# A change to a kernel

A Trainium2 kernel in Tile. Each change is traced through the code before it is run; then its result is given, and at the end why.

## The inputs

From the reference program:

~~~python
D_MODEL = 1024
BATCH = 1
SEQ = 512
DEPTH = 1
PLE_DIM = 256
D_POOL = 512
POOL_WINDOWS = (2, 4, 8, 16)
N_POOL_GROUPS = len(POOL_WINDOWS)
POOL_GROUP = D_POOL // N_POOL_GROUPS
D_ATTN = D_MODEL - D_POOL
N_HEADS = 8
HEAD_DIM = D_ATTN // N_HEADS
MOBA_BLOCK = 256
MOBA_TOPK = 3
Q_CHUNK = 32
NUM_BUCKETS = 32
MAX_DISTANCE = 128
D_FF = 2816
CONV_WIDTH = 3
EPS = 1e-6
D_IN = D_POOL + 3 * D_ATTN
kernel_name = "hybrid_pool_moba_convffn_block"
_drawn_inputs = setup_inputs
def setup_inputs(seed: int = 0) -> dict:
    key = jax.random.key(seed)
    ks = jax.random.split(key, 20)
    f32 = jnp.float32
    nrm = lambda k, shape, s: jax.random.normal(k, shape, f32) * s
    gain = lambda k: 1.0 + nrm(k, (DEPTH, D_MODEL), 0.05)
    return {
        "x": nrm(ks[0], (BATCH, SEQ, D_MODEL), 1.0),
        "p": nrm(ks[1], (DEPTH, BATCH, SEQ, PLE_DIM), 1.0),
        "rel_bias": nrm(ks[2], (NUM_BUCKETS, N_HEADS), 0.5),
        "g_mix_pre": gain(ks[3]),
        "g_mix_post": gain(ks[4]),
        "g_ffn_pre": gain(ks[5]),
        "g_ffn_post": gain(ks[6]),
        "w_in": nrm(ks[7], (DEPTH, D_MODEL, D_IN), D_MODEL ** -0.5),
        "w_pool": nrm(ks[8], (DEPTH, N_POOL_GROUPS, POOL_GROUP, POOL_GROUP), POOL_GROUP ** -0.5),
        "pool_scale": 1.0 + nrm(ks[9], (DEPTH, D_POOL), 0.1),
        "w_out": nrm(ks[10], (DEPTH, D_MODEL, D_MODEL), D_MODEL ** -0.5),
        "w_up": nrm(ks[11], (DEPTH, D_MODEL, 2 * D_FF), D_MODEL ** -0.5),
        "conv_w": nrm(ks[12], (DEPTH, CONV_WIDTH, D_FF), CONV_WIDTH ** -0.5),
        "conv_b": nrm(ks[13], (DEPTH, D_FF), 0.02),
        "w_down": nrm(ks[14], (DEPTH, D_FF, D_MODEL), D_FF ** -0.5),
        "w_ple": nrm(ks[15], (DEPTH, PLE_DIM, D_MODEL), PLE_DIM ** -0.5),
        "w_ple_gate": nrm(ks[16], (DEPTH, D_MODEL, D_MODEL), D_MODEL ** -0.5),
    }
def setup_inputs(seed=0):
    import zlib
    import numpy as np
    out = dict(_drawn_inputs(seed))
    spreads = {}
    factors = {'conv_b': 5.198}
    for name, (base, spread) in spreads.items():
        noise = np.random.default_rng([zlib.crc32(name.encode()), seed]).standard_normal(out[name].shape)
        drawn = base * np.exp(spread * noise) if base else spread * noise
        out[name] = __import__('jax').numpy.asarray(drawn.astype(out[name].dtype))
    for name, factor in factors.items():
        out[name] = (out[name] * factor).astype(out[name].dtype)
    return out
~~~

## The kernel

This version passes the check below.

~~~python
import math
from contextlib import ExitStack
import numpy as np
import concourse.bass as bass
import concourse.tile as tile
from concourse import mybir
from concourse._compat import with_exitstack
from concourse.masks import make_identity
F32 = mybir.dt.float32
F32R = mybir.dt.float32r
AF = mybir.ActivationFunctionType
ALU = mybir.AluOpType
PSUM = bass.MemoryType.PSUM
DRAM = bass.MemoryType.DRAM
P = 128
S = 512
D = 1024
NT = S // P
KD = D // P
PLE = 256
H = 8
DH = 64
FF = 2816
NF = FF // P
EPS = 1e-6
VW = 640
MASKED = 3.0e38
GELU_C = math.sqrt(2.0 / math.pi)
GELU_A = 0.044715
class _Weights:
    RAW, PAIRS = 2, 6
    def __init__(self, nc, pool):
        self.nc, self.pool = nc, pool
        self.chunks, self.raw, self.pairs = [], {}, {}
        self.loaded = self.split = self.used = 0
    def cols(self, w, col):
        self.chunks.append((w[:, col:col + 256].rearrange("(k p) c -> p k c", p=P), 2))
    def rows(self, w, k0, n, col, width):
        src = w[k0 * P:(k0 + n) * P, col:col + width]
        self.chunks.append((src.rearrange("(k p) c -> p k c", p=P), 1))
    def load(self, between=None):
        c = self.loaded
        src, _ = self.chunks[c]
        raw = self.pool.tile([P, 2048], F32, tag="raw", name=f"raw{c}", bufs=self.RAW)
        self.raw[c] = raw.rearrange("p (a b) -> p a b", a=src.shape[1])
        n = 2 if c < 2 else 1
        step = src.shape[1] // n
        for i in range(n):
            part = slice(i * step, (i + 1) * step)
            self.nc.sync.dma_start(self.raw[c][:, part, :], src[:, part, :])
            if between is not None:
                between(i)
        self.loaded += 1
    def ahead(self, n):
        while self.split < min(self.used + n, 2 * len(self.chunks)):
            c, s = divmod(self.split, 2)
            while self.loaded <= c:
                self.load()
            raw, axis = self.raw[c], self.chunks[c][1]
            half = raw.shape[axis] // 2
            part = slice(s * half, (s + 1) * half)
            view = raw[:, part, :] if axis == 1 else raw[:, :, part]
            pair = []
            for kind in "hl":
                t = self.pool.tile([P, 1024], F32R, tag="w" + kind, name=f"w{kind}{self.split}", bufs=self.PAIRS)
                pair.append(t.rearrange("p (a b) -> p a b", a=view.shape[1]))
            self.nc.scalar.copy(pair[0], view)
            self.nc.vector.tensor_sub(pair[1], view, pair[0].bitcast(F32))
            self.pairs[self.split] = pair
            self.split += 1
            if s == 1:
                del self.raw[c]
                while self.loaded < min(c + 1 + self.RAW, len(self.chunks)):
                    self.load()
    def take(self):
        self.ahead(1)
        self.used += 1
        return self.pairs.pop(self.used - 1)
@with_exitstack
def hybrid_layer(ctx, tc, x, p, rel_bias, g_mix_pre, g_mix_post, g_ffn_pre, g_ffn_post, w_in, w_pool,
                 pool_scale, w_out, w_up, conv_w, conv_b, w_down, w_ple, w_ple_gate, onehot, out):
    nc = tc.nc
    act, dve, pool, pe, sp = nc.scalar, nc.vector, nc.gpsimd, nc.tensor, nc.sync
    const = ctx.enter_context(tc.tile_pool(name="const", bufs=1))
    small = ctx.enter_context(tc.tile_pool(name="small", bufs=6))
    keep = ctx.enter_context(tc.tile_pool(name="keep", bufs=1))
    wts = ctx.enter_context(tc.tile_pool(name="wts", bufs=1))
    psum = ctx.enter_context(tc.tile_pool(name="psum", bufs=1, space=PSUM))
    dram = ctx.enter_context(tc.tile_pool(name="dram", bufs=1, space=DRAM))
    banks = {"mm": 2, "s": 3, "pt": 3}
    def bank(name, tag="mm"):
        return psum.tile([P, 512], F32, tag=tag, name=name, bufs=banks[tag])
    W = _Weights(nc, wts)
    for k0 in (0, 4):
        W.rows(w_in, k0, 4, 1536, 512)
    W.cols(w_in, 512)
    W.cols(w_in, 1024)
    W.cols(w_in, 0)
    W.cols(w_in, 768)
    W.cols(w_in, 1280)
    W.cols(w_in, 256)
    for n in range(2):
        for k0 in (0, 4):
            W.rows(w_out, k0, 4, 512 * n, 512)
    for fb in range(NF // 2):
        W.cols(w_up, 256 * fb)
        W.cols(w_up, FF + 256 * fb)
        if fb == 0:
            W.rows(w_ple, 0, 2, 0, D)
    for _ in range(2):
        for fb in range(NF // 2):
            W.rows(w_down, 2 * fb, 2, 0, D)
    for n in range(2):
        for k0 in (0, 4):
            W.rows(w_ple_gate, k0, 4, 512 * n, 512)
    def mm3(o, st, mv, first, last):
        pe.matmul(o, st[1], mv[0], start=first, stop=False)
        pe.matmul(o, st[0], mv[1], start=False, stop=False)
        pe.matmul(o, st[0], mv[0], start=False, stop=last)
    def split(pair, src):
        act.copy(pair[0], src)
        dve.tensor_sub(pair[1], src, pair[0].bitcast(F32))
    ident = const.tile([P, P], F32, name="ident")
    make_identity(nc, ident)
    cols = const.tile([P, 4 * NF + 4], F32, name="cols")
    cw = cols[:, :4 * NF].rearrange("p (w f) -> p w f", w=4)
    pscale = cols[:, 4 * NF:]
    mhalf = const.tile([P, 1], F32, name="mhalf")
    pool.memset(mhalf, -0.5)
    def gains(pl, g, name):
        t = pl.tile([P, D], F32, name=name)
        pool.dma_start(t, bass.AP(tensor=g.tensor, offset=g.offset, ap=[[0, P], [1, D]]))
        return t
    def mean_square(src, junk, name):
        ms = small.tile([P, 1], F32, tag="ms", name=name)
        act.activation(junk, src, AF.Square, scale=D ** -0.5, accum_out=ms)
        return ms
    def rstd_of(ms, name, add=EPS):
        r = small.tile([P, 1], F32, tag="rstd", name=name)
        pool.tensor_scalar(r, ms, add, None, op0=ALU.add)
        pool.tensor_tensor(out=r, in0=r, in1=mhalf, op=ALU.pow)
        return r
    hT = [keep.tile([P, NT, KD, P], F32R, name=f"hT{i}") for i in range(2)]
    def put_transposed(t, src, tag):
        for c in range(2):
            ps = bank(f"tr{t}_{c}", tag)
            for k in range(4):
                pe.transpose(ps[:, k * P:(k + 1) * P], src[:, (4 * c + k) * P:(4 * c + k + 1) * P], ident)
            split([q[:, t, 4 * c:4 * c + 4] for q in hT], ps.rearrange("p (k q) -> p k q", k=4))
    def h_moving(k, half=None):
        part = slice(0, NT) if half is None else slice(2 * half, 2 * half + 2)
        return [q[:, part, k, :] for q in hT]
    def h_stationary(t, k):
        return [q[:, t, k, :] for q in hT]
    def token_product(o, t, subs, ks, first, last, st):
        for k in ks:
            mm3(o, st(t, k), [q[:, k % 2, :] for q in subs[k // 2]], first and k == ks[0], last and k == ks[-1])
    ph1 = ExitStack()
    yt_pool = ph1.enter_context(tc.tile_pool(name="yt", bufs=1, side="right"))
    yT = [yt_pool.tile([P, KD, S], F32R, name=f"yT{i}") for i in range(2)]
    at = ExitStack()
    ap_ = at.enter_context(tc.tile_pool(name="attn", bufs=1, reuse_waits="tile"))
    V = ap_.tile([P, NT, H // 2, 2, 2, DH], F32R, name="V")
    early_ctx = ExitStack()
    early = early_ctx.enter_context(tc.tile_pool(name="early", bufs=1))
    ones = early.tile([1, P], F32, name="ones")
    pool.memset(ones, 1.0)
    g_row = early.tile([1, D], F32, name="g_row")
    xs = [early.tile([P, D], F32, name=f"xa{t}") for t in range(NT)]
    def load_x(t):
        sp.dma_start(xs[t], x[t * P:(t + 1) * P, :])
    sp.dma_start(g_row, bass.AP(tensor=g_mix_pre.tensor, offset=g_mix_pre.offset, ap=[[0, 1], [1, D]]))
    load_x(0)
    W.load(lambda i: load_x(1) if i == 1 else None)
    W.load(lambda i: load_x(2) if i == 1 else None)
    load_x(3)
    oh = early.tile([32, VW], F32, name="oh")
    pool.dma_start(oh, onehot)
    rb = early.tile([32, H], F32, name="rb")
    pool.dma_start(rb, rel_bias)
    W.load()
    rows = early.tile([4 * NF + 4, P], F32, name="rows")
    sp.dma_start(rows[:3 * NF], conv_w.rearrange("w (f p) -> (w f) p", p=P))
    sp.dma_start(rows[3 * NF:4 * NF], conv_b.rearrange("(f p) -> f p", p=P))
    sp.dma_start(rows[4 * NF:], pool_scale.rearrange("(g p) -> g p", p=P))
    idle = bank("idle", "mm")
    def busy(n):
        for _ in range(n):
            pe.transpose(idle[:, :P], ident, ident)
    busy(8)
    g_ps = [bank(f"g_pre{c}", "s") for c in range(2)]
    for c in range(2):
        pe.matmul(g_ps[c], ones, g_row[:, c * 512:(c + 1) * 512], start=True, stop=True)
    busy(5)
    hn = {}
    def first_norm(t):
        hn[t] = early.tile([P, D], F32, tag="hn", name=f"hn{t}", bufs=2)
        r = rstd_of(mean_square(xs[t], hn[t], f"msx{t}"), f"rx{t}")
        for c in range(2):
            part = slice(c * 512, (c + 1) * 512)
            dve.scalar_tensor_tensor(hn[t][:, part], xs[t][:, part], r, g_ps[c], op0=ALU.mult, op1=ALU.mult)
    vps = {}
    def keep_values(t):
        v = vps[t].rearrange("p (g e d) -> p g e d", e=2, d=DH)
        for e in range(2):
            split((V[:, t, :, e, e, :], V[:, t, :, e, 1 - e, :]), v[:, :, e, :])
    def value_part(t, ks, first, last):
        if first:
            vps[t] = bank(f"v{t}")
        token_product(vps[t], t, vsub, ks, first, last, h_stationary)
    vsub = []
    first_norm(0)
    W.ahead(1)
    put_transposed(0, hn[0], "pt")
    vb = early.tile([H, VW], F32, name="vb")
    vb_ps = [bank("vb0", "s"), bank("vb1", "pt")]
    for c in range(2):
        pe.matmul(vb_ps[c][:H, :VW // 2], rb, oh[:, c * VW // 2:(c + 1) * VW // 2], start=True, stop=True)
    W.ahead(2)
    first_norm(1)
    vsub += [W.take() for _ in range(2)]
    value_part(0, range(4), True, False)
    vsub += [W.take() for _ in range(2)]
    first_norm(2)
    put_transposed(1, hn[1], "pt")
    for c in range(2):
        act.mul(vb[:, c * VW // 2:(c + 1) * VW // 2], vb_ps[c][:H, :VW // 2], -1.0)
    pool.memset(vb[:, S:], MASKED)
    value_part(0, range(4, KD), False, True)
    first_norm(3)
    put_transposed(2, hn[2], "pt")
    keep_values(0)
    value_part(1, range(KD), True, True)
    scr = dram.tile([H, P, VW], F32, name="scr")
    sp.dma_start(scr, vb[:, None, :].to_broadcast([H, P, VW]))
    T = {}
    def load_bias(hp):
        T[hp] = ap_.tile([P, 2, S], F32, tag="T", name=f"T{hp}", bufs=2)
        sp.dma_start(T[hp], bass.AP(tensor=scr.tensor, offset=scr.offset + 2 * hp * P * VW + 127,
                                    ap=[[VW - 1, P], [P * VW, 2], [1, S]]))
    load_bias(0)
    load_bias(1)
    put_transposed(3, hn[3], "pt")
    ps = bank("rows", "pt")
    pe.transpose(ps[:, :4 * NF + 4], rows, ident[:4 * NF + 4, :4 * NF + 4])
    act.copy(cols, ps[:, :4 * NF + 4])
    W.ahead(2)
    keep_values(1)
    value_part(2, range(KD), True, True)
    keep_values(2)
    value_part(3, range(KD), True, True)
    keep_values(3)
    early_ctx.close()
    ap2 = at.enter_context(tc.tile_pool(name="attn2", bufs=1, reuse_waits="tile"))
    wpool = ap2.tile([P, S], F32, tag="t", name="wpool", bufs=1).rearrange("p (g d) -> p g d", g=4)
    sp.dma_start(wpool, w_pool.rearrange("g c d -> c g d"))
    wp = [ap2.tile([P, 4, P], F32R, name=f"wp{i}") for i in range(2)]
    inv_count = ap2.tile([P, 16], F32, name="inv_count")
    pool.iota(inv_count, pattern=[[1, 16]], base=1, channel_multiplier=0, allow_small_or_imprecise_dtypes=True)
    dve.reciprocal(inv_count, inv_count)
    ub = [ap2.tile([P, 16 + S], F32, name=f"u{i}") for i in range(3)]
    for u in ub:
        pool.memset(u[:, :16], 0.0)
    def project(name, tag="mm", n=3):
        w = W.take()
        ps = bank(name, tag)
        for k in range(KD):
            mm3(ps, [q[:, k, :] for q in w], h_moving(k), k == 0, k == KD - 1)
        W.ahead(n)
        return ps
    Q, KH, KL, L = {}, {}, {}, {}
    halves = (slice(0, DH), slice(DH, P))
    def query(hp):
        ps = project(f"q{hp}")
        for e in range(2):
            h, own = 2 * hp + e, halves[e]
            Q[h] = ap2.tile([P, S], F32R, tag=f"Q{e}", name=f"Q{h}", bufs=2)
            act.mul(Q[h][own, :], ps[own, :], -(DH ** -0.5))
            dve.scalar_tensor_tensor(Q[h][halves[1 - e], :], ps[own, :], -(DH ** -0.5), Q[h][own, :].bitcast(F32),
                                     op0=ALU.mult, op1=ALU.subtract)
    def key(hp):
        ps = project(f"k{hp}")
        KL[hp] = ap2.tile([P, S], F32R, tag="KL", name=f"KL{hp}", bufs=2)
        for e in range(2):
            h, own = 2 * hp + e, halves[e]
            KH[h] = ap2.tile([P, S], F32R, tag=f"KH{e}", name=f"KH{h}", bufs=2)
            act.copy(KH[h][own, :], ps[own, :])
            act.copy(KH[h][halves[1 - e], :], ps[own, :])
            dve.tensor_sub(KL[hp][own, :], ps[own, :], KH[h][own, :].bitcast(F32))
    place = {3: (0, 0, 768), 2: (1, 0, 384), 1: (2, 0, 128), 0: (2, 256, 0)}
    def scores(h):
        hp, e = divmod(h, 2)
        own = halves[e]
        bk = [bank(f"s{h}_{b}", "s") for b in range(3)]
        for i, (b, c, _) in place.items():
            q, n = slice(i * P, (i + 1) * P), max(i + 1, 2) * P
            pe.matmul(bk[b][:, c:c + n], Q[h][:, q], KH[h][:, :n], start=True, stop=False)
            pe.matmul(bk[b][:, c:c + n], Q[h][own, q], KL[hp][own, :n], start=False, stop=True)
        L[h] = ap2.tile([P, 1280], F32, tag="L", name=f"L{h}", bufs=1)
        m = small.tile([P, 12], F32, tag="m", name=f"m{h}", bufs=2)
        for i, (b, c, o) in place.items():
            n = (i + 1) * P
            l = L[h][:, o:o + n]
            dve.tensor_tensor_reduce(out=l, in0=bk[b][:, c:c + n], in1=T[hp][:, e, S - n:], scale=1.0, scalar=MASKED,
                                     op0=ALU.add, op1=ALU.min, accum_out=m[:, i:i + 1])
            act.activation(l, l, AF.Exp, bias=m[:, i:i + 1], scale=-1.0, accum_out=m[:, 4 + i:5 + i])
        if e and hp < 2:
            load_bias(hp + 2)
        dve.reciprocal(m[:, 8:], m[:, 4:8])
        for i, (b, c, o) in place.items():
            l = L[h][:, o:o + (i + 1) * P]
            dve.tensor_scalar_mul(l, l, m[:, 8 + i:9 + i])
    PT = [ap2.tile([P, 1408], F32R, name=f"PT{i}") for i in range(2)]
    pool.memset(ub[0], 0.0)
    for q in PT:
        act.copy(q[:, :P], ub[0][:, :P])
    groups = (((0, 0), (0, 1), (0, 2), (0, 3)), ((1, 1), (1, 2), (1, 3)), ((2, 2), (2, 3), (3, 3)))
    def transposes(h):
        at_ = P
        for b, blocks in enumerate(groups):
            ps = bank(f"pt{h}_{b}", "pt")
            for c, (j, i) in enumerate(blocks):
                o = place[i][2] + j * P
                pe.transpose(ps[:, c * P:(c + 1) * P], L[h][:, o:o + P], ident)
            n = len(blocks) * P
            split([q[:, at_:at_ + n] for q in PT], ps[:, :n])
            at_ += n
    def moving(q, j):
        if j < 3:
            o = (P, P + 512, P + 896)[j]
            return q[:, o:o + (NT - j) * P]
        return q.rearrange("p (a b) -> p a b", b=P)[:, 0::10, :]
    def values(h):
        hp, e = divmod(h, 2)
        ps = bank(f"o{h}")
        for j in range(NT):
            o = ps[:, min(j, 2) * P:]
            if j == 3:
                o = o.rearrange("p (a b) -> p a b", b=P)
            w = V[:, j, hp, e].rearrange("p a d -> p (a d)")
            for c in (1, 0):
                pe.matmul(o, w, moving(PT[c], j), start=j == 0 and c == 1, stop=j == NT - 1 and c == 0)
        rows = slice(e * DH, (e + 1) * DH)
        other = slice((1 - e) * DH, (2 - e) * DH)
        hi, lo = (q[rows, 4 + hp, :] for q in yT)
        t = ap2.tile([P, S], F32, tag="t", name=f"t{h}", bufs=1)
        act.copy(t[rows, :], ps[other, :])
        act.copy(hi, ps[rows, :])
        dve.tensor_sub(ps[rows, :], ps[rows, :], hi.bitcast(F32))
        dve.tensor_add(lo, ps[rows, :], t[rows, :])
    pooled = {}
    def pool_in(g):
        w = 2 << g
        ps = project(f"u{g}", n=4 if g == 3 else 3)
        act.copy(ub[0][:, 16:], ps)
        src = ub[0]
        for lvl in range(g + 1):
            nxt = ub[1 + lvl % 2]
            pool.tensor_tensor(out=nxt[:, 16:], in0=src[:, 16:], in1=src[:, 16 - (1 << lvl):16 + S - (1 << lvl)],
                               op=ALU.add)
            src = nxt
        pool.tensor_tensor(out=src[:, 16:16 + w], in0=src[:, 16:16 + w], in1=inv_count[:, :w], op=ALU.mult)
        pool.tensor_scalar(src[:, 16 + w:], src[:, 16 + w:], 1.0 / w, None, op0=ALU.mult)
        pooled[g] = ap2.tile([P, S], F32, tag="pd", name=f"pd{g}", bufs=1)
        pool.tensor_tensor(out=pooled[g], in0=src[:, 16:], in1=ub[0][:, 16:], op=ALU.subtract)
    def pool_mid(g):
        src = pooled[g]
        pooled[g] = [ap2.tile([P, S], F32R, tag=f"p{i}", name=f"p{i}_{g}", bufs=1) for i in range(2)]
        split(pooled[g], src)
    def pool_out(g, tag="mm"):
        mp = bank(f"mix{g}", tag)
        mm3(mp, [q[:, g, :] for q in wp], pooled[g], True, True)
        act.mul(yT[0][:, g, :], mp, pscale[:, g:g + 1])
        dve.scalar_tensor_tensor(yT[1][:, g, :], mp, pscale[:, g:g + 1], yT[0][:, g, :].bitcast(F32),
                                 op0=ALU.mult, op1=ALU.subtract)
    def y_stationary(t, k):
        return [q[:, k, t * P:(t + 1) * P] for q in yT]
    yb = {}
    part = (4, 5, 0, 1, 6)
    query(0)
    query(1)
    key(0)
    key(1)
    split(wp, wpool)
    scores(0)
    fills = {0: [lambda: pool_in(0)], 1: [lambda: pool_in(1)],
             2: [lambda: query(2), lambda: pool_out(0)],
             3: [lambda: query(3), lambda: key(2), lambda: pool_out(1)],
             4: [lambda: key(3)], 5: [lambda: pool_in(2)],
             6: [lambda: pool_in(3)]}
    after = {0: lambda: pool_mid(0), 1: lambda: pool_mid(1), 5: lambda: pool_mid(2)}
    wo = []
    def out_part(t, n, ks, first, last):
        if not wo:
            wo.extend(W.take() for _ in range(4))
        if first:
            yb[t, n] = bank(f"y{t}_{n}", "mm" if t == 0 else "s")
        token_product(yb[t, n], t, wo, ks, first, last, y_stationary)
    fills[7] = [lambda: out_part(0, 0, part, True, False)]
    for h in range(H):
        for f in fills[h]:
            f()
        if h:
            values(h - 1)
            if h - 1 in after:
                after[h - 1]()
        transposes(h)
        if h < H - 1:
            scores(h + 1)
    out_part(1, 0, part, True, False)
    pool_out(2, "pt")
    values(H - 1)
    pool_mid(3)
    out_part(2, 0, part, True, False)
    pool_out(3, "pt")
    out_part(3, 0, part, True, False)
    at.close()
    res = ctx.enter_context(tc.tile_pool(name="res", bufs=1, reuse_waits="tile"))
    X = [res.tile([P, D], F32, name=f"x{t}") for t in range(NT)]
    E = res.tile([P, NT, D], F32, name="ple")
    op_ = ph1.enter_context(tc.tile_pool(name="outp", bufs=1, side="right", reuse_waits="tile"))
    g_post = gains(op_, g_mix_post, "g_mix_post")
    g_pre = gains(op_, g_ffn_pre, "g_ffn_pre")
    for t in range(NT):
        pool.dma_start(X[t], x[t * P:(t + 1) * P, :])
    pT = [res.tile([P, 2, S], F32R, name=f"pT{i}") for i in range(2)]
    pin = op_.tile([P, NT, PLE], F32, name="pin")
    pool.dma_start(pin, p.rearrange("(t q) c -> q t c", q=P))
    ya = [op_.tile([P, D], F32, tag="ya", name=f"ya{t}", bufs=4) for t in range(NT)]
    s0 = []
    for t in range(NT):
        out_part(t, 0, (2, 3, 7), False, True)
        if t == NT - 1:
            wo = [W.take() for _ in range(4)]
            W.ahead(1)
        junk = op_.tile([P, D], F32, tag="hn", name=f"junk{t}", bufs=2)
        ms = mean_square(yb[t, 0], junk[:, :512], f"msy{t}_0")
        s = op_.tile([P, 1], F32, tag="s0", name=f"s0_{t}", bufs=NT)
        pool.tensor_scalar(s, ms, EPS, None, op0=ALU.add)
        s0.append(s)
        dve.tensor_mul(ya[t][:, :512], yb[t, 0], g_post[:, :512])
        if t < NT - 1:
            W.ahead(2)
    def second_norm(t, n=0):
        hn = op_.tile([P, D], F32, tag="hn", name=f"h2n{t}", bufs=2)
        ms = mean_square(yb[t, 1], hn[:, :512], f"msy{t}_1")
        dve.tensor_mul(ya[t][:, 512:], yb[t, 1], g_post[:, 512:])
        r = rstd_of(ms, f"ry{t}", s0[t])
        dve.scalar_tensor_tensor(X[t], ya[t], r, X[t], op0=ALU.mult, op1=ALU.add)
        if t:
            put_transposed(t - 1, h2[t - 1], "pt")
        ms = mean_square(X[t], hn, f"msh{t}")
        dve.tensor_mul(ya[t], X[t], g_pre)
        r = rstd_of(ms, f"rh{t}")
        W.ahead(n)
        dve.tensor_scalar_mul(hn, ya[t], r)
        h2.append(hn)
    h2 = []
    low, high = range(4), range(4, KD)
    first = []
    def up_half(i, half):
        w, ps = first[i]
        for k in range(KD):
            mm3(ps[:, half * 256:(half + 1) * 256], [q[:, k, :] for q in w], h_moving(k, half), k == 0, k == KD - 1)
    def up_part(i):
        first.append((W.take(), bank(f"up{i}", "mm" if i < 2 else "s")))
        up_half(i, 0)
    out_part(0, 1, range(KD), True, True)
    for k in range(2):
        ps = bank(f"trp{k}", "pt")
        for t in range(NT):
            pe.transpose(ps[:, t * P:(t + 1) * P], pin[:, t, k * P:(k + 1) * P], ident)
        split([q[:, k, :] for q in pT], ps)
    W.ahead(2)
    second_norm(0)
    out_part(1, 1, range(KD), True, True)
    out_part(2, 1, low, True, False)
    second_norm(1)
    out_part(2, 1, high, False, True)
    out_part(3, 1, low, True, False)
    second_norm(2)
    out_part(3, 1, high, False, True)
    W.ahead(3)
    up_part(0)
    second_norm(3, 3)
    up_part(1)
    up_part(2)
    put_transposed(3, h2[3], "pt")
    W.ahead(2)
    up_part(3)
    c_ = {}
    def gate_post(f, pg):
        c0 = cp.tile([P, S], F32, tag="c0", name=f"c0_{f}", bufs=3)
        act.activation(c0, pg, AF.Identity, bias=cw[:, 3, f:f + 1], scale=cw[:, 2, f:f + 1])
        dve.scalar_tensor_tensor(c0[:, 1:], pg[:, :S - 1], cw[:, 1, f:f + 1], c0[:, 1:], op0=ALU.mult, op1=ALU.add)
        dve.scalar_tensor_tensor(c0[:, 2:], pg[:, :S - 2], cw[:, 0, f:f + 1], c0[:, 2:], op0=ALU.mult, op1=ALU.add)
        c_[f] = c0
        return lambda: gelu(f)
    def gelu(f):
        c0 = c_[f]
        sq = cp.tile([P, S], F32, tag="sq", name=f"sq_{f}")
        act.square(sq, c0)
        dve.tensor_scalar(sq, sq, GELU_A * GELU_C, GELU_C, op0=ALU.mult, op1=ALU.add)
        dve.tensor_mul(sq, sq, c0)
        act.activation(sq, sq, AF.Tanh)
        dve.scalar_tensor_tensor(c0, sq, 1.0, c0, op0=ALU.add, op1=ALU.mult)
    def value_post(f, pv):
        dve.scalar_tensor_tensor(M[:, f, :], c_.pop(f), 0.5, pv, op0=ALU.mult, op1=ALU.mult)
    ph1.close()
    late = ExitStack()
    lp = late.enter_context(tc.tile_pool(name="late", bufs=1, reuse_waits="tile"))
    M = lp.tile([P, NF, S], F32, name="M")
    dn_ctx = ExitStack()
    dp = dn_ctx.enter_context(tc.tile_pool(name="down", bufs=2, side="right", reuse_waits="tile"))
    g_post = gains(dp, g_ffn_post, "g_ffn_post")
    m_ = {}
    def m_split(i):
        if i < 2 * NF and i not in m_:
            pair, f = divmod(i, NF)
            m_[i] = [dp.tile([P, 2 * P], F32R, tag=f"m{c}", name=f"m{c}_{i}", bufs=3) for c in "hl"]
            split(m_[i], M[:, f, 2 * pair * P:2 * (pair + 1) * P])
    cp_ctx = ExitStack()
    cp = cp_ctx.enter_context(tc.tile_pool(name="conv", bufs=2, side="right", reuse_waits="tile"))
    rest = lambda: None
    for i, (post, f) in enumerate(((gate_post, 0), (gate_post, 1), (value_post, 0), (value_post, 1))):
        up_half(i, 1)
        W.ahead(min(3 + i, 5))
        more = post(f, first[i][1])
        rest()
        rest = more or (lambda: None)
    we = [W.take() for _ in range(2)]
    def embedding(t, n):
        ps = bank(f"e{t}_{n}", "pt")
        for k in range(2):
            mm3(ps, [q[:, k, t * P:(t + 1) * P] for q in pT], [q[:, 0, n * 512:(n + 1) * 512] for q in we[k]],
                k == 0, k == 1)
        act.copy(E[:, t, n * 512:(n + 1) * 512], ps)
    tags = ("mm", "s", "mm", "s", "s")
    u = 0
    for fb in range(1, NF // 2):
        for post in (gate_post, value_post):
            for f in (2 * fb, 2 * fb + 1):
                ps = project(f"{post.__name__[:4]}{f}", tags[u % 5])
                rest()
                rest = post(f, ps) or (lambda: None)
                if f == NF - 1 and post is gate_post:
                    for c in range(3):
                        m_split(c)
                if u < 4:
                    embedding(u, 0)
                    embedding(u, 1)
                u += 1
    cp_ctx.close()
    zp = dn_ctx.enter_context(tc.tile_pool(name="down2", bufs=2, side="right", reuse_waits="tile"))
    def third_norm(t, acc):
        z = zp.tile([P, D], F32, tag="z", name=f"z{t}")
        ms = [mean_square(acc[n], z[:, n * 512:(n + 1) * 512], f"msd{t}_{n}") for n in range(2)]
        yield
        s = small.tile([P, 1], F32, tag="s1", name=f"s1_{t}")
        pool.tensor_scalar(s, ms[0], EPS, None, op0=ALU.add)
        r = rstd_of(ms[1], f"rd{t}", s)
        for n in range(2):
            dve.tensor_mul(z[:, n * 512:(n + 1) * 512], acc[n], g_post[:, n * 512:(n + 1) * 512])
            yield
        dve.scalar_tensor_tensor(X[t], z, r, X[t], op0=ALU.mult, op1=ALU.add)
        yield
        put_transposed(t, X[t], "mm" if t == 0 else "s")
        yield
    def steps(gens):
        for g in gens:
            yield from g
    todo = iter(())
    for pair in range(2):
        t0 = 2 * pair
        tg = ("mm", "mm", "s", "s") if pair == 0 else ("s", "pt", "pt", "pt")
        acc = [[bank(f"d{t0 + a}_{n}", tg[2 * a + n]) for n in range(2)] for a in range(2)]
        for f in range(NF):
            i = pair * NF + f
            for c in range(3):
                m_split(i + c)
            w = W.take()
            m = m_.pop(i)
            m_[i] = None
            for a in range(2):
                for n in range(2):
                    mm3(acc[a][n], [q[:, a * P:(a + 1) * P] for q in m], [q[:, 0, n * 512:(n + 1) * 512] for q in w],
                        f == 0, f == NF - 1)
            W.ahead(4)
            next(todo, None)
        todo = steps([third_norm(t0 + a, acc[a]) for a in range(2)])
    late.close()
    gp = dn_ctx.enter_context(tc.tile_pool(name="gatep", bufs=3, side="right", reuse_waits="tile"))
    def gate_out(t, c0, width, ps):
        cols = slice(c0, c0 + width)
        sg = gp.tile([P, width], F32, tag="sg", name=f"sg{t}_{c0}")
        act.activation(sg, ps, AF.Sigmoid)
        dve.tensor_mul(sg, sg, E[:, t, cols])
        dve.tensor_add(sg, sg, X[t][:, cols])
        sp.dma_start(out[t * P:(t + 1) * P, cols], sg)
    for _ in range(4):
        next(todo)
    wq = [W.take() for _ in range(4)]
    for n in range(2):
        for t in range(NT):
            if n and t == NT - 1:
                for c in range(0, 512, 256):
                    ps = bank(f"g{t}_{n}_{c}")
                    sub = [[q[:, :, c:c + 256] for q in w] for w in wq]
                    token_product(ps[:, c:c + 256], t, sub, range(KD), True, True, h_stationary)
                    gate_out(t, n * 512 + c, 256, ps[:, c:c + 256])
                continue
            ps = bank(f"g{t}_{n}")
            token_product(ps, t, wq, range(KD), True, True, h_stationary)
            if n == 0 and t < 2:
                next(todo)
                if t == 0:
                    for _ in range(4):
                        next(todo)
            if n == 0 and t == NT - 1:
                wq = [W.take() for _ in range(4)]
            elif n == 0 and t:
                W.ahead(2)
            gate_out(t, n * 512, 512, ps)
    dn_ctx.close()
def _bias_onehot():
    n = np.arange(S - 1, -1, -1)
    nf = np.maximum(n, 1).astype(np.float32)
    large = 16 + (np.log(nf / np.float32(16)) / np.float32(math.log(8.0)) * np.float32(16)).astype(np.int32)
    bucket = np.where(n < 16, n, np.minimum(large, 31))
    oh = np.zeros((32, VW), np.float32)
    oh[bucket, np.arange(S)] = 1.0
    return oh
_INS = ["x", "p", "rel_bias", "g_mix_pre", "g_mix_post", "g_ffn_pre", "g_ffn_post", "w_in", "w_pool",
        "pool_scale", "w_out", "w_up", "conv_w", "conv_b", "w_down", "w_ple", "w_ple_gate"]
_LEAD = {"x": 1, "p": 2, "rel_bias": 0}
def kernel(**inputs):
    import concourse.bacc as bacc
    from concourse.bass_utils import run_bass_kernel_spmd
    nc = bacc.Bacc("TRN2", target_bir_lowering=False, num_devices=1)
    arrays, args = {}, []
    def add(name, a):
        arrays[f"in_{name}"] = a
        args.append(nc.dram_tensor(f"in_{name}", a.shape, mybir.dt.from_np(a.dtype), kind="ExternalInput").ap())
    for name in _INS:
        a = np.ascontiguousarray(inputs[name])
        add(name, a.reshape(a.shape[_LEAD.get(name, 1):]))
    add("onehot", _bias_onehot())
    out = nc.dram_tensor("out", (S, D), F32, kind="ExternalOutput").ap()
    with tile.TileContext(nc) as tc:
        with tc.manual_schedule():
            hybrid_layer(tc, *args, out)
    r = run_bass_kernel_spmd(nc, [arrays], core_ids=[0])
    return r.results[0]["out"].reshape(1, S, D)
~~~

## The check

Each version is built for the chip and then run in the instruction-level simulator with its race detector on. The run must end, and the outputs must be finite and agree with the reference within bounds. A version can fail by a data race, a semaphore race, a deadlock, NaN or inf, wrong values, a read of memory that it has not written, or a refusal by the build. The simulator fills memory that was never written with NaN and refuses most reads of bytes that still belong to an earlier tile. Tile gives a tile its slot at its first write; tiles of one tag take their slots in the order in which the code first writes them, while other ready work may be reordered; a deadlock over slots is found when the kernel is built.

## Change 1, to the kernel above

~~~diff
--- before.py
+++ after.py
@@ -33,6 +33,7 @@
         self.nc, self.pool = nc, pool
         self.chunks, self.raw, self.pairs = [], {}, {}
         self.loaded = self.split = self.used = 0
+        self.pending = []
     def cols(self, w, col):
         self.chunks.append((w[:, col:col + 256].rearrange("(k p) c -> p k c", p=P), 2))
     def rows(self, w, k0, n, col, width):
@@ -51,9 +52,11 @@
             if between is not None:
                 between(i)
         self.loaded += 1
-    def ahead(self, n):
+    def ahead_hi(self, n):
         while self.split < min(self.used + n, 2 * len(self.chunks)):
             c, s = divmod(self.split, 2)
+            if self.loaded <= c:
+                self.ahead_lo()
             while self.loaded <= c:
                 self.load()
             raw, axis = self.raw[c], self.chunks[c][1]
@@ -65,13 +68,20 @@
                 t = self.pool.tile([P, 1024], F32R, tag="w" + kind, name=f"w{kind}{self.split}", bufs=self.PAIRS)
                 pair.append(t.rearrange("p (a b) -> p a b", a=view.shape[1]))
             self.nc.scalar.copy(pair[0], view)
+            self.pairs[self.split] = pair
+            self.pending.append((c, s, view, pair))
+            self.split += 1
+    def ahead_lo(self):
+        for c, s, view, pair in self.pending:
             self.nc.vector.tensor_sub(pair[1], view, pair[0].bitcast(F32))
-            self.pairs[self.split] = pair
-            self.split += 1
             if s == 1:
                 del self.raw[c]
                 while self.loaded < min(c + 1 + self.RAW, len(self.chunks)):
                     self.load()
+        self.pending = []
+    def ahead(self, n):
+        self.ahead_hi(n)
+        self.ahead_lo()
     def take(self):
         self.ahead(1)
         self.used += 1
@@ -203,7 +213,9 @@
     def keep_values(t):
         v = vps[t].rearrange("p (g e d) -> p g e d", e=2, d=DH)
         for e in range(2):
-            split((V[:, t, :, e, e, :], V[:, t, :, e, 1 - e, :]), v[:, :, e, :])
+            act.copy(V[:, t, :, e, e, :], v[:, :, e, :])
+        for e in range(2):
+            dve.tensor_sub(V[:, t, :, e, 1 - e, :], v[:, :, e, :], V[:, t, :, e, e, :].bitcast(F32))
     def value_part(t, ks, first, last):
         if first:
             vps[t] = bank(f"v{t}")
@@ -261,12 +273,17 @@
     ub = [ap2.tile([P, 16 + S], F32, name=f"u{i}") for i in range(3)]
     for u in ub:
         pool.memset(u[:, :16], 0.0)
-    def project(name, tag="mm", n=3):
+    norms = []
+    def finish_norm():
+        while norms:
+            norms.pop()()
+    def project(name, tag="mm", n=2):
         w = W.take()
         ps = bank(name, tag)
         for k in range(KD):
             mm3(ps, [q[:, k, :] for q in w], h_moving(k), k == 0, k == KD - 1)
         W.ahead(n)
+        finish_norm()
         return ps
     Q, KH, KL, L = {}, {}, {}, {}
     halves = (slice(0, DH), slice(DH, P))
@@ -276,6 +293,8 @@
             h, own = 2 * hp + e, halves[e]
             Q[h] = ap2.tile([P, S], F32R, tag=f"Q{e}", name=f"Q{h}", bufs=2)
             act.mul(Q[h][own, :], ps[own, :], -(DH ** -0.5))
+        for e in range(2):
+            h, own = 2 * hp + e, halves[e]
             dve.scalar_tensor_tensor(Q[h][halves[1 - e], :], ps[own, :], -(DH ** -0.5), Q[h][own, :].bitcast(F32),
                                      op0=ALU.mult, op1=ALU.subtract)
     def key(hp):
@@ -286,9 +305,11 @@
             KH[h] = ap2.tile([P, S], F32R, tag=f"KH{e}", name=f"KH{h}", bufs=2)
             act.copy(KH[h][own, :], ps[own, :])
             act.copy(KH[h][halves[1 - e], :], ps[own, :])
+        for e in range(2):
+            h, own = 2 * hp + e, halves[e]
             dve.tensor_sub(KL[hp][own, :], ps[own, :], KH[h][own, :].bitcast(F32))
     place = {3: (0, 0, 768), 2: (1, 0, 384), 1: (2, 0, 128), 0: (2, 256, 0)}
-    def scores(h):
+    def scores(h, ahead=0):
         hp, e = divmod(h, 2)
         own = halves[e]
         bk = [bank(f"s{h}_{b}", "s") for b in range(3)]
@@ -297,6 +318,7 @@
             pe.matmul(bk[b][:, c:c + n], Q[h][:, q], KH[h][:, :n], start=True, stop=False)
             pe.matmul(bk[b][:, c:c + n], Q[h][own, q], KL[hp][own, :n], start=False, stop=True)
         L[h] = ap2.tile([P, 1280], F32, tag="L", name=f"L{h}", bufs=1)
+        W.ahead_hi(ahead)
         m = small.tile([P, 12], F32, tag="m", name=f"m{h}", bufs=2)
         for i, (b, c, o) in place.items():
             n = (i + 1) * P
@@ -306,10 +328,13 @@
             act.activation(l, l, AF.Exp, bias=m[:, i:i + 1], scale=-1.0, accum_out=m[:, 4 + i:5 + i])
         if e and hp < 2:
             load_bias(hp + 2)
-        dve.reciprocal(m[:, 8:], m[:, 4:8])
-        for i, (b, c, o) in place.items():
-            l = L[h][:, o:o + (i + 1) * P]
-            dve.tensor_scalar_mul(l, l, m[:, 8 + i:9 + i])
+        W.ahead_lo()
+        def norm():
+            dve.reciprocal(m[:, 8:], m[:, 4:8])
+            for i, (b, c, o) in place.items():
+                l = L[h][:, o:o + (i + 1) * P]
+                dve.tensor_scalar_mul(l, l, m[:, 8 + i:9 + i])
+        norms.append(norm)
     PT = [ap2.tile([P, 1408], F32R, name=f"PT{i}") for i in range(2)]
     pool.memset(ub[0], 0.0)
     for q in PT:
@@ -351,7 +376,7 @@
     pooled = {}
     def pool_in(g):
         w = 2 << g
-        ps = project(f"u{g}", n=4 if g == 3 else 3)
+        ps = project(f"u{g}", n=4 if g == 3 else 2)
         act.copy(ub[0][:, 16:], ps)
         src = ub[0]
         for lvl in range(g + 1):
@@ -396,7 +421,7 @@
         if first:
             yb[t, n] = bank(f"y{t}_{n}", "mm" if t == 0 else "s")
         token_product(yb[t, n], t, wo, ks, first, last, y_stationary)
-    fills[7] = [lambda: out_part(0, 0, part, True, False)]
+    fills[7] = [lambda: out_part(0, 0, part, True, False), finish_norm]
     for h in range(H):
         for f in fills[h]:
             f()
@@ -406,7 +431,7 @@
                 after[h - 1]()
         transposes(h)
         if h < H - 1:
-            scores(h + 1)
+            scores(h + 1, 3)
     out_part(1, 0, part, True, False)
     pool_out(2, "pt")
     values(H - 1)
@@ -540,7 +565,7 @@
     for fb in range(1, NF // 2):
         for post in (gate_post, value_post):
             for f in (2 * fb, 2 * fb + 1):
-                ps = project(f"{post.__name__[:4]}{f}", tags[u % 5])
+                ps = project(f"{post.__name__[:4]}{f}", tags[u % 5], 3)
                 rest()
                 rest = post(f, ps) or (lambda: None)
                 if f == NF - 1 and post is gate_post:
@@ -564,7 +589,7 @@
             yield
         dve.scalar_tensor_tensor(X[t], z, r, X[t], op0=ALU.mult, op1=ALU.add)
         yield
-        put_transposed(t, X[t], "mm" if t == 0 else "s")
+        put_transposed(t, X[t], "mm" if t < 2 else "s")
         yield
     def steps(gens):
         for g in gens:
~~~

### Trace

1. The hunks, in order.
- `self.pending = []`: a new list.
- `ahead_hi`: allocates `wh`/`wl` pairs (6 slots each), issues the ScalarE copy, defers the subtraction; flushes before a load.
- `ahead_lo`: the VectorE subtraction, `del self.raw[c]`, loads into `raw` (2 slots). `ahead` runs both.
- `keep_values`: copies first, subtractions second; `V`, tag `mm`.
- `project`: default `n` 3 to 2, calls `finish_norm()`.
- `query`, `key`: ScalarE loop, then VectorE loop.
- `scores`: `W.ahead_hi(ahead)` before the softmax, `W.ahead_lo()` after it; normalisation of `L` (1 slot) with `m` (2 slots) deferred into `norms`.
- `pool_in`: `n` 3 to 2 for g below 3.
- `fills[7]` gains `finish_norm`; `scores(h + 1, 3)`.
- Up loop passes `n=3` explicitly.
- `third_norm`: t=1 transposes into tag `mm` instead of `s`.

2. Is every `wl` half written before a matmul reads it? `take` calls `self.ahead(1)`, which ends in `ahead_lo()`. Inside `scores` no `take` lies between `ahead_hi` and `ahead_lo`, so `pending` is empty at every take. `del self.raw[c]` removes only a dictionary entry, and `view` is kept in `pending`.

3. Can deferring the release of `raw` block a load? In `ahead_hi`, a load of chunk c needs the slot of chunk c-2, whose readers may be pending. The line `if self.loaded <= c: self.ahead_lo()` issues them first. In `ahead_lo`, after s=1 of chunk c, loads run up to c+2, whose slot is that of c, and both halves of c were just subtracted. Outside `scores`, a multi-pair `ahead(4)` orders all copies before all subtractions; after chunk c-1 is released, c and c+1 are loaded, and reaching c+2 triggers the flush. The early third `W.load()` is traced before the readers of `raw0`, unchanged, on the sync queue; the first `W.ahead(1)` reads `raw0`, already loaded.

4. Pair counts through attention (`used`/`split`). Four `vsub` takes give used 4; `W.ahead(2)` gives split 6. `query(0)` takes 4, split 7; `query(1)` 5, split 8; `key(0)` 6, split 9; `key(1)` 7, used 8, split 10. `scores(0)` has ahead 0: nothing.
- h=0: `pool_in(0)` takes 8, split 11; `scores(1,3)` split 12.
- h=2: `query(2)` takes 10; h=3 takes 11 and 12, used 13, split 15; `scores(4,3)` split 16.
- h=4 takes 13, h=5 takes 14, `scores(6,3)` gives used 15, split 18.
- h=6: `pool_in(3)` takes 15, `ahead(4)` split 20; `scores(7,3)` asks for 19, nothing.
- h=7: `wo` takes 16 to 19.
Pair j uses the slot of j-6. With split at most used+4, pair used+3 replaces used-3, whose matmuls are already issued. Pair 19 replaces 13. The take order, and so the weight each projection gets, is unchanged.

5. Raw chunks at those points. At `query(0)`, pair 6 is chunk 3; pair 5 (s=1 of chunk 2) loaded up to chunk 4. At `scores(1,3)`, pair 11 is s=1 of chunk 5, loaded after pair 7; its `ahead_lo` loads chunk 7. Each `self.raw[c]` lookup finds an entry.

6. Is `L[h]` normalised before `transposes(h)` reads it? Each loop trip runs `fills[h]` first. Fills 0 and 1 call `pool_in`, 2 `query(2)`, 3 `query(3)`, 4 `key(3)`, 5 and 6 `pool_in`: each goes through `project`, which calls `finish_norm()`. Fill 7 lists `finish_norm` itself. `norms` holds one entry at a time. `norm` closes over the `h` and `m` of its own `scores` call, so it scales the right tile. `L[h+1]` is first written in `scores(h + 1)`, after `transposes(h)`. The `m` slot of h-2 was last read by a norm two trips earlier.

7. Does the new position of `norm` form a cycle on VectorE? It now stands after the subtractions of `project`'s `W.ahead(n)`, which need ScalarE copies and free pair slots, freed by earlier matmuls. `reciprocal` needs the `Exp` accumulators from `scores`, issued earlier. The `project` matmuls need an `mm` bank released by evacuations traced earlier. At h=7, `out_part(0,0,part)` reads `yT` rows 4, 5, 0, 1, 6; row 6 comes from `values(4)` and `values(5)`, both issued by h=6. None of this depends on the norm. In `scores`, the added ScalarE copies sit before the `Exp` calls and need only a loaded chunk and a slot from step 4.

8. `keep_values`: e=0 writes hi at `[0,0]`, lo at `[0,1]`; e=1 hi at `[1,1]`, lo at `[1,0]`. The four regions are disjoint, and each subtraction reads its own hi, copied in the first loop. One PSUM input per VectorE instruction; operands are those `split` had. In `query` and `key`, `Q[h]`, `KH[h]` are set in the first loop and read by key in the second. The Trainium skill, PSUM — Partial Sum Buffer, warns that two engines on one bank and quadrant collide even when both read; these are accesses to one pool tile, which Tile serialises per bank in trace order.

9. After attention. `wo = [W.take() ...]` at t=3 takes 20 to 23; `W.ahead(2)` at t<3 splits 20, 21 into the slots of 14, 15. `W.ahead(1)` splits 24, and 22, 23 and 24 together replace 16, 17 and 18, whose last matmuls were issued in `out_part(3, 0, ...)`. The counts equal those before, since split was 20 in both versions. The up loop keeps n=3.

10. Tag `mm` (2 slots) in the down phase. `d0_0`, `d0_1` take both. In pair 1, `next(todo)` at f=0 squares, f=1,2 multiplies (last reads of `d0_*`), f=4 `tr0_0`, `tr0_1` take both slots and are split at once. f=5 to 8 run norm 1; f=9 `tr1_0` replaces `tr0_0`, `tr1_1` replaces `tr0_1`, both released by splits traced at f=4. Those splits write `hT`, whose last readers were the up matmuls. Next `mm` tiles are `g0_0`, `g1_0`, following `tr1_*`. No cycle arises.

11. Tag `s` (3 slots) without `tr1`. Slots hold `d1_0`, `d1_1`, `d2_0`. `d1_*` are released at f=6,7. The four `next(todo)` read `d2_0` last in the second step. After `g0_0`, `tr2_0`, `tr2_1` need two slots, and all three are free; `tr3_*` after `g1_0` take the third slot and that of `tr2_0`. `hT[:, 2]` and `hT[:, 3]` are written before tokens 2 and 3 read them, as before.

12. Space. No tile, shape or `bufs` changes; PSUM stays at 2+3+3 banks.

13. Weighing. The arithmetic is unchanged, and only trace order and one tag move. The riskiest new access is `transposes(h)` reading `L[h]` before scaling, which would give wrong values; `finish_norm()` in `project` and in `fills[7]` closes it for all eight heads. Next is a slot deadlock on `raw`, closed by `if self.loaded <= c: self.ahead_lo()`. The version is expected to pass.

Verdict before the run: it passes the check (chance of passing: 85 in 100).

### Result

The version passed the check.

## Why change 1 passed

A near version deadlocked:

~~~text
DeadlockException: Deadlock detected!
Tile wh15_594 (needed by I-596, InstTensorCopy from kernel.py::68) is waiting for a slot of tag 'wh' of pool 'wts' (bufs=6); all of that tag's slots are held by wh10_577, wh11_580, wh12_583, wh13_586, wh14_591, wh9_548.
Tile raw9_605 (needed by I-606, InstDMACopy from kernel.py::51) is waiting for a slot of tag 'raw' of pool 'wts' (bufs=2); all of that tag's slots are held by raw7_589, raw8_597.
If the tiles on a line above must be live at the same time, raise bufs= for their tag or give some of them another tag.
  line 672, in kernel: with tile.TileContext(nc) as tc:
~~~

From that version to this one:

~~~diff
--- before.py
+++ after.py
@@ -56,4 +56,6 @@
         while self.split < min(self.used + n, 2 * len(self.chunks)):
             c, s = divmod(self.split, 2)
+            if self.loaded <= c:
+                self.ahead_lo()
             while self.loaded <= c:
                 self.load()
@@ -308,5 +310,5 @@
             dve.tensor_sub(KL[hp][own, :], ps[own, :], KH[h][own, :].bitcast(F32))
     place = {3: (0, 0, 768), 2: (1, 0, 384), 1: (2, 0, 128), 0: (2, 256, 0)}
-    def scores(h, n=0):
+    def scores(h, ahead=0):
         hp, e = divmod(h, 2)
         own = halves[e]
@@ -317,5 +319,5 @@
             pe.matmul(bk[b][:, c:c + n], Q[h][own, q], KL[hp][own, :n], start=False, stop=True)
         L[h] = ap2.tile([P, 1280], F32, tag="L", name=f"L{h}", bufs=1)
-        W.ahead_hi(n)
+        W.ahead_hi(ahead)
         m = small.tile([P, 12], F32, tag="m", name=f"m{h}", bufs=2)
         for i, (b, c, o) in place.items():
~~~

The weakest place is the lookahead inside `scores`. The rule comes from the message: tag `wh` has `bufs=6`, so while all six slots are held, a copy into a new pair needs the matmuls of one of the holding pairs to finish first.

In the near version the parameter was `n`, and the score loop rebinds it: `q, n = slice(...), max(i + 1, 2) * P`. The last key of `place` is 0, so `W.ahead_hi(n)` received 256. In `scores(0)`, with used 8 and split 10, ScalarE got copies for pairs 10, 11, 12 and onward ahead of the `Exp` calls.

`wh14` could take the slot of pair 8, which `pool_in(0)` consumes. `wh15` needed the slot of `wh9`, and the message lists `wh9` to `wh14` as holders. The likely cycle: pair 9 is read in `pool_in(1)`, after `transposes(0)`, which needs the `Exp` calls queued behind the `wh15` copy. `raw7` holds pairs 14 and 15 and stays live, so `raw9` is likely blocked as a consequence.

The name `ahead` is not rebound, so it stays 0 or 3, and each new pair replaces one whose matmuls are already traced. The original kernel had the same rebinding, with no lookahead call reading `n`. Tile found the deadlock while building, so no program existed.

On a chip. No chip run of this version is shown, and a pass in the simulator leaves that open.

The trace in hindsight. Step 4 decided it: with `ahead` at 0 or 3, every pair replaces one already consumed, and its counts recompute correctly. It took those values without checking that the score loop leaves the parameter intact, which is where the near version broke.

Step 13 credits the wrong line: a deadlock on `raw` "closed by `if self.loaded <= c: self.ahead_lo()`". That branch fires only when one call reaches a fourth new pair (from an odd `split`) or a fifth (from an even one), and by count no call here splits more than two (not run). `raw` is kept safe by the short lookahead and the loads in `ahead_lo`. Step 3's "reaching c+2 triggers the flush" describes a case this version does not reach. Step 6's "two trips earlier" overcounts from the write: `scores(h)` writes `m` in trip h-1 and the norm of h-2 runs in trip h-2, one trip before, which still frees the slot. Step 7's queue order passed the build and the simulator; no chip run of it is shown.

To carry over. When a lookahead count is passed into an existing function, check that no loop in the body rebinds its name before the call. Then count the tiles it opens against `bufs`, and find where the oldest holder's reader stands relative to work queued behind the new write.
